# A change to a kernel

A Trainium2 kernel in Tile. Each change is traced through the code before it is run; then its result is given, and at the end why.

## The inputs

From the reference program:

~~~python
D_MODEL = 1024
BATCH = 1
SEQ = 256
DEPTH = 2
D_MIX = D_MODEL
HEAD_DIM = 64
RWKV_WIDTH = D_MIX // 2
RWKV_HEADS = RWKV_WIDTH // HEAD_DIM
MOBA_WIDTH = D_MIX - RWKV_WIDTH
MOBA_HEADS = MOBA_WIDTH // HEAD_DIM
DECAY_LORA = 64
ICLR_LORA = 64
GATE_LORA = 128
RWKV_PROJ = 3 * RWKV_WIDTH + DECAY_LORA + ICLR_LORA + GATE_LORA
MOBA_PROJ = 3 * MOBA_WIDTH
D_PROJ = RWKV_PROJ + MOBA_PROJ
LNX_EPS = 64e-5
MOBA_BLOCK = 256
MOBA_TOPK = 3
MOBA_Q_CHUNK = 16
REL_BUCKETS = 32
REL_MAX_DISTANCE = 1024
MEM_LEN = 256
XATTN_HEADS = 4
XATTN_HEAD_DIM = D_MODEL // XATTN_HEADS
D_FF = ((8 * D_MODEL // 3 + 127) // 128) * 128
FFN_RES_WEIGHT = 0.5
NORM_EPS = 1e-6
kernel_name = "hybrid_rwkv7_moba_macaron"
_drawn_inputs = setup_inputs
def setup_inputs(seed: int = 0) -> dict:
    key = jax.random.key(seed)
    ks = iter(jax.random.split(key, 40))
    f32 = jnp.float32
    def nrm(shape, scale):
        return scale * jax.random.normal(next(ks), shape, f32)
    def dense(fan_in, fan_out):
        return nrm((DEPTH, fan_in, fan_out), fan_in ** -0.5)
    def gain(n):
        return 1.0 + nrm((DEPTH, n), 0.02)
    W = RWKV_WIDTH
    return {
        "x": nrm((BATCH, SEQ, D_MODEL), 1.0),
        "mem": nrm((BATCH, MEM_LEN, D_MODEL), 1.0),
        "rel_bias": nrm((MOBA_HEADS, REL_BUCKETS), 0.5),
        "final_norm_g": 1.0 + nrm((D_MODEL,), 0.02),
        "ffn1_norm_g": gain(D_MODEL),
        "ffn1_w_in": dense(D_MODEL, 2 * D_FF),
        "ffn1_w_out": dense(D_FF, D_MODEL),
        "mix_norm_g": gain(D_MODEL),
        "w_mix_in": dense(D_MODEL, D_PROJ),
        "w_mix_out": dense(D_MIX, D_MODEL),
        "rwkv_mu": jax.random.uniform(next(ks), (DEPTH, RWKV_PROJ), f32),
        "rwkv_w0": jnp.linspace(-6.0, -1.0, W, dtype=f32)[None, :] + nrm((DEPTH, W), 0.1),
        "rwkv_w_up": nrm((DEPTH, DECAY_LORA, W), 0.5 * DECAY_LORA ** -0.5),
        "rwkv_a0": nrm((DEPTH, W), 0.1),
        "rwkv_a_up": dense(ICLR_LORA, W),
        "rwkv_g_up": dense(GATE_LORA, W),
        "rwkv_k_k": 0.85 + nrm((DEPTH, W), 0.02),
        "rwkv_k_a": 1.0 + nrm((DEPTH, W), 0.02),
        "rwkv_r_k": nrm((DEPTH, RWKV_HEADS, HEAD_DIM), 0.1),
        "rwkv_ln_g": gain(W),
        "rwkv_ln_b": nrm((DEPTH, W), 0.02),
        "xattn_norm_g": gain(D_MODEL),
        "mem_norm_g": gain(D_MODEL),
        "xattn_w_q": dense(D_MODEL, D_MODEL),
        "xattn_w_kv": dense(D_MODEL, 2 * D_MODEL),
        "xattn_w_o": dense(D_MODEL, D_MODEL),
        "ffn2_norm_g": gain(D_MODEL),
        "ffn2_w_in": dense(D_MODEL, 2 * D_FF),
        "ffn2_w_out": dense(D_FF, D_MODEL),
    }
def setup_inputs(seed=0):
    import zlib
    import numpy as np
    out = dict(_drawn_inputs(seed))
    spreads = {}
    factors = {'final_norm_g': 3.007,
     'ffn1_norm_g': 4.018,
     'rwkv_w_up': 2.992,
     'rwkv_a0': 2.693,
     'rwkv_k_k': 8.0,
     'rwkv_k_a': 4.998,
     'rwkv_ln_g': 5.605,
     'rwkv_ln_b': 5.243,
     'xattn_norm_g': 8.0,
     'mem_norm_g': 8.0,
     'ffn2_norm_g': 5.361}
    for name, (base, spread) in spreads.items():
        noise = np.random.default_rng([zlib.crc32(name.encode()), seed]).standard_normal(out[name].shape)
        drawn = base * np.exp(spread * noise) if base else spread * noise
        out[name] = jnp.asarray(drawn.astype(out[name].dtype))
    for name, factor in factors.items():
        out[name] = (out[name] * factor).astype(out[name].dtype)
    return out
~~~

## The kernel

This version passes the check below. Parts that the changes do not touch are left out, as marked.

~~~python
import math
from functools import partial
from itertools import islice
from contextlib import ExitStack, nullcontext
import concourse.bass as bass
import concourse.tile as tile
from concourse import mybir
FT = mybir.dt.float32
FR = mybir.dt.float32r
I32 = mybir.dt.int32
AF = mybir.ActivationFunctionType
OP = mybir.AluOpType
AX = mybir.AxisListType
D = 1024
S = 256
L = 2
DFF = 2816
NB = DFF // 256
KT = D // 128
CH = 64
NCH = S // CH
NORM_EPS = 1e-6
LNX_EPS = 64e-5
DECAY_C = math.exp(-0.5)
NEG = -1e30
XA, XBB, XY = 1.3, 0.0, 1.2
XI, XM, XC, XG = 1.0, 2.6, 1.2, 1.0
SQ = 3
AF_, AO = (7, 5), (3, 3)
HN, HM = 2, ("square", "scaled")
TURN = 5
CU = {"b": 1, "ffn": 1, "out": 1, "tail": 2, "a": 2, "q": 2, "qk": 1, "v": 1, "w": 1}
RS = -0.5 * (3.0 / 8.0) ** 3
WB = 5
HEAP = {"e": 15, "xn": 4, "kv": 2, "sv": 2, "mo": 6, "ym": 2}
SMALL = {"k1": 6, "k2": 4, "k3": 2, "k4": 4, "n16": 4, "n8": 4, "n1": 6, "nr": 4}
BANKS = {"acc": 4, "tr": 2, "pm": 2}
G_FFN1, G_MIX, G_XA, G_MEM, G_FFN2 = 0, 8, 16, 24, 32
P_MU, P_W0, P_A0, P_KK, P_KA, P_RK, P_LNG, P_LNB = 40, 54, 58, 62, 66, 70, 74, 78
NPAR = 82
C_ID, C_MB, C_MK, C_HT, C_IND, C_SCAN, C_HB, C_HM, C_TM, C_PAR = 0, 128, 256, 384, 512, 640, 896, 1024, 1028, 1032
NCON = 1034
def body(tc, ctx, I, out):
    nc = tc.nc
    cons = ctx.enter_context(tc.tile_pool(name="cons", bufs=1))
    wp = ctx.enter_context(tc.tile_pool(name="wp", bufs=1))
    hp = ctx.enter_context(tc.tile_pool(name="hp", bufs=1))
    sp = ctx.enter_context(tc.tile_pool(name="sp", bufs=1))
    ps = ctx.enter_context(tc.tile_pool(name="ps", bufs=1, space=bass.MemoryType.PSUM))
    dr = ctx.enter_context(tc.tile_pool(name="dr", bufs=1, space=bass.MemoryType.DRAM))
    V = nc.vector
    A = nc.scalar
    count = [0]
    loads = []
    marks, hold = {}, []
    def nm(p):
        count[0] += 1
        return f"{p}{count[0]}"
    def H(shape, dt=FT, name="h", tag="e"):
        return hp.tile(shape, dt, name=nm(name), tag=tag, bufs=HEAP[tag])
    def SM(shape, dt=FT, name="s", tag="sm"):
        return sp.tile(shape, dt, name=nm(name), tag=tag, bufs=SMALL.get(tag, 8))
    def BANK(tag):
        return ps.tile([128, 512], FT, name=nm(tag), tag=tag, bufs=BANKS[tag])
    def tt(out_, a, b, op):
        return V.tensor_tensor(out=out_, in0=a, in1=b, op=op)
    def stt(out_, a, s, b, op0, op1):
        V.scalar_tensor_tensor(out_, a, s, b, op0=op0, op1=op1)
    def copy(out_, in_, **k):
        return A.activation(out_, in_, AF.Copy, **k)
    def split(hi, lo, src, behind=()):
        copy(hi, src)
        with after(behind):
            tt(lo, src, hi.bitcast(FT), OP.subtract)
    def in_two(z):
        return z[:, 0:256], z[:, 256:512]
    def after(ins):
        return tc.issue_after(ins[0]) if ins else nullcontext()
    def mm(o, a, b, start=True, stop=True):
        return nc.tensor.matmul(o, a, b, start=start, stop=stop, skip_group_check=True).ins
    def mm3(o, a, b, first, last):
        mm(o, a[0], b[0], first, False)
        mm(o, a[0], b[1], False, False)
        return mm(o, a[1], b[0], False, last)
    def load(src, cuts, heap=False):
        raw = wp.tile([128, 2048], FT, name=nm("raw"), tag="raw", bufs=2)
        loads.append(nc.sync.dma_start(raw, src).ins)
        halves, pieces = [], []
        for i in range(2):
            if heap:
                hi, lo = (H([128, 1024], FR, "wb") for _ in range(2))
            else:
                hi, lo = (wp.tile([128, 1024], FR, name=nm(t), tag=t, bufs=WB) for t in ("whi", "wlo"))
# ... lines 94 to 99 left out
    def unit(src, cuts, heap=False, behind=(), low=()):
        halves, pieces = preload.pop() if preload else load(src, cuts, heap)
        with ExitStack() as st:
            if hold and hold.pop():
                for m in HM:
                    st.enter_context(tc.issue_after(marks[m]))
            for i, z in enumerate(pieces):
                with after(behind if 2 * i >= len(pieces) else []):
                    split(*z, low)
        return halves
    def rsqrt(v, n, tag):
        r = SM([128, n], name="rs", tag=tag)
        t = SM([128, n], name="rt", tag=tag)
        V.tensor_scalar(r.bitcast(I32), v.bitcast(I32), -0.5, float(0x5F3759DF), op0=OP.mult, op1=OP.add)
        def square():
            if n == 1:
                stt(t, r, v, r, OP.mult, OP.mult)
            else:
                tt(t, r, r, OP.mult)
                tt(t, t, v, OP.mult)
        square()
        stt(t, t, -10.0 / 3.0, t, OP.add, OP.mult)
        stt(r, t, 5.0, r, OP.add, OP.mult)
        square()
        stt(r, t, -3.0 * (8.0 / 3.0) ** 2, r, OP.add, OP.mult)
        return r
    x = [cons.tile([128, D], FT, name=f"x{t}") for t in range(2)]
    con = cons.tile([128, NCON], FT, name="con")
    par = cons.tile([128, L, NPAR], FT, name="par")
    nc.scalar.dma_start(par[:, 0, 0:8], I["params"][:, 0, 0:8])
    ident = con[:, C_ID:C_ID + 128]
    omu = cons.tile([128, L, 14], FT, name="omu")
    aux = cons.tile([128, L, 12], FT, name="aux")
    def constants(i):
        with tc.issue_after(loads[-1]):
            c = slice(128 + 227 * i, min(355 + 227 * i, NCON))
            nc.sync.dma_start(con[:, c], I["consts"][:, c])
    def aux_params():
        with tc.issue_after(loads[-1]):
            nc.sync.dma_start(par[:, 0, 8:NPAR], I["params"][:, 0, 8:NPAR])
            nc.sync.dma_start(par[:, 1, :], I["params"][:, 1, :])
        V.tensor_scalar(omu, par[:, :, P_MU:P_MU + 14], -1.0, 1.0, op0=OP.mult, op1=OP.add)
        V.tensor_scalar(aux[:, :, 0:4], par[:, :, P_KK:P_KK + 4], -RS, None, op0=OP.mult)
        V.tensor_scalar(aux[:, :, 4:8], par[:, :, P_KA:P_KA + 4], -1.0, None, op0=OP.mult)
        V.tensor_scalar(aux[:, :, 8:12], par[:, :, P_LNG:P_LNG + 4], RS, None, op0=OP.mult)
    def norm_rows(xt):
        ss = SM([128, 2], name="ss", tag="n2")
        for n in range(2):
            junk = SM([128, 512], name="junk", tag="k2")
            marks["square"] = A.activation(junk, xt[:, n * 512:(n + 1) * 512], AF.Square, scale=1.0 / 32.0,
                                           accum_out=ss[:, n:n + 1]).ins
        v = SM([128, 1], name="v", tag="n1")
        V.tensor_scalar(v, ss[:, 0:1], ss[:, 1:2], NORM_EPS, op0=OP.add, op1=OP.add)
        return rsqrt(v, 1, "n1")
    def spread(rs):
        p = BANK("tr")
        for t, r in enumerate(rs):
            rb = SM([128, 128], name="rb", tag="k1")
            V.tensor_scalar(rb, r.to_broadcast([128, 128]), RS, None, op0=OP.mult)
            nc.tensor.transpose(p[:, t * 128:(t + 1) * 128], rb, ident)
        rT = H([128, S], name="rT", tag="mo")
        copy(rT, p[:, 0:S])
        return rT
    def norm_T(xt, put):
        r = norm_rows(xt)
        rows = [SM([128, 512], name="xs", tag="k2") for _ in range(2)]
        for n, xs in enumerate(rows):
            marks["scaled"] = V.tensor_scalar(xs, xt[:, n * 512:(n + 1) * 512], r, RS, op0=OP.mult,
                                              op1=OP.mult).ins
        def turn(behind):
            for n, xs in enumerate(rows):
                p = BANK("tr").rearrange("p (k t) -> p k t", k=4)
                with after(behind):
                    for k in range(4):
                        nc.tensor.transpose(p[:, k, :], xs[:, k * 128:(k + 1) * 128], ident)
                put(n, p)
        return turn
    def XT(tag="xn"):
        return [H([128, 2, 2, S], FR, "xt", tag) for _ in range(4)]
    def tok(xT, k, t):
        return tuple(xT[k // 2][:, k % 2, i, t * 128:(t + 1) * 128] for i in range(2))
    def feat(xT, k):
        return tuple(xT[k // 2][:, k % 2, i, :] for i in range(2))
    def put_pair(xT, j, src):
        split(xT[j][:, :, 0, :], xT[j][:, :, 1, :], src)
    def normed(g):
        xT = []
        def do(t, later=False):
            if not xT:
                xT.extend(XT())
            def put(n, p):
                for k in range(4):
                    kk = 4 * n + k
                    hi, lo = tok(xT, kk, t)
                    copy(hi, p[:, k, :], scale=g[:, kk:kk + 1])
                    stt(lo, p[:, k, :], g[:, kk:kk + 1], hi.bitcast(FT), OP.mult, OP.subtract)
            turn = norm_T(x[t], put)
            return turn if later else turn([])
        return xT, do
    def proj_b(xT, ws):
        ws = [tuple(a.rearrange("p (k n) -> p k n", k=2) for a in h) for h in ws]
        acc = []
        for t in range(2):
            acc.append(BANK("acc"))
            for k in range(KT):
                mm3(acc[t], tok(xT, k, t), tuple(a[:, k % 2, :] for a in ws[k // 2]),
                    k == 0, k == KT - 1)
            yield acc[t]
    ready = []
    def ahead(src, u):
        if u == 0:
            ready.clear()
        ready.extend(unit(src[u], CU["b"], True))
    def col_a(acc, xT, w):
        w = tuple(a.rearrange("p (k m) -> p k m", k=KT) for a in w)
        for k in range(KT):
            mm3(acc, tuple(a[:, k, :] for a in w), feat(xT, k), k == 0, k == KT - 1)
    def proj_a(xT, src, cuts, low=()):
        acc = BANK("acc").rearrange("p (c t) -> p c t", c=2)
        for c, w in enumerate(unit(src, cuts, low=low)):
            col_a(acc[:, c, :], xT, w)
        return acc
    def proj_out(lhs, src, nk, scale, post, following=None, split_tail=False):
        acc = [[BANK("acc") for _ in range(2)] for _ in range(2)]
        nu = nk // 2
        def do(w, k, t, n):
            return mm3(acc[t][n], lhs(k, t), tuple(a[:, n * 512:(n + 1) * 512] for a in w),
                       k == 0, k == nk - 1)
# ... lines 228 to 241 left out
        for t in range(2):
            early = 2 * t if split_tail or following is not None else 0
            steps = [(n, i) for i in range(early) for n in range(2)]
            steps += [(n, i) for n in range(2) for i in range(early, 4)]
            for m, (n, i) in enumerate(steps):
                with after([done] if apart and t and m == 0 else []):
                    done = do(w[i], nk - 4 + i, t, n)
                if turn and m == TURN:
                    turn([done])
                if i == 3:
                    xs = x[t][:, n * 512:(n + 1) * 512]
                    if scale:
                        stt(xs, acc[t][n], scale[t], xs, OP.mult, OP.add)
                    else:
                        tt(xs, acc[t][n], xs, OP.add)
            turn = post(t, apart and t == 0)
            if t and following is not None:
                hold[:] = [1] * HN
            yield
    def run(gen):
        for _ in gen:
            pass
    def ffn(xT, w_in, w_out, post, following, early=None, first=None, scale=None):
        early = early or {}
        hT = [None] * (DFF // 256)
        def put_h(j, i, p):
            if hT[j] is None:
                hT[j] = H([128, 2, 2, S], FR, "hT")
            split(hT[j][:, i, 0, :], hT[j][:, i, 1, :], p)
        p = BANK("tr").rearrange("p (k t) -> p k t", k=2)
        for t, acc in enumerate(first or proj_b(xT, ready)):
            h = SM([128, 256], name="h", tag="k1")
            A.activation(h, acc[:, 0:256], AF.Silu, **({"scale": scale[0][t]} if scale else {}))
# ... lines 275 to 279 left out
        for j in range(2, DFF // 128):
            sums = []
            for half_ in unit(w_in[j], CU["ffn"]):
# ... lines 283 to 289 left out
                copy(z, acc[:, S:2 * S])
                tt(z, acc[:, 0:S], z, OP.add)
                if scale and not sums:
                    tt(z, z, scale[1], OP.mult)
# ... lines 294 to 302 left out
    def memory():
# ... lines 304 to 306 left out
        for i in range(19):
            j, n = i % 8, i % 8 // 4
            with tc.issue_after(loads[-1]):
                if i < 8:
                    c = slice(j % 4 * 256, j % 4 * 256 + 256)
# ... lines 312 to 327 left out
    def mem_load(l):
        if l == 0:
            return mems
        m = [H([128, 4, S], name="memT", tag="sv") for _ in range(2)]
        for n in range(2):
            nc.gpsimd.dma_start(m[n].rearrange("p c t -> p (c t)"), scr_mem[n])
        return m
    def mem_operand(m):
        mT = XT()
        for j in range(4):
            src = m[j // 2][:, 2 * (j % 2):2 * (j % 2) + 2, :]
            copy(mT[j][:, :, 0, :], src)
            marks["memory" if j else "first"] = tt(mT[j][:, :, 1, :], src, mT[j][:, :, 0, :].bitcast(FT), OP.subtract).ins
        return mT
    def xattn(l, xT, kTf, vx, post, following):
        v, vgen = vx
        kT = XT("e")
        for j in range(4):
            with after([marks["chunk", 1]]):
                put_pair(kT, j, kTf[j // 2][:, 2 * (j % 2):2 * (j % 2) + 2, :])
        qT = XT("e")
        oT = [None] * 4
        P_ = {}
        def scores(h):
            put_pair(qT, h, proj_a(xT, I["w_q"][l, h], CU["q"], () if h else [marks["scaled"]]))
            s = BANK("pm").rearrange("p (t m) -> p t m", t=2)
            for t in range(2):
# ... lines 355 to 390 left out
        og = proj_out(lambda k, t: tok(oT, k, t), I["w_o"][l], KT, None, post, following)
        next(og)
        mixv(3)
        run(og)
    scr_t = dr.tile([8, 384], FT, name="scr_t")
    scr_b = dr.tile([128, 8 * 384], FT, name="scr_b")
    table = []
    def bias_load():
        oh = SM([32, S], name="oh", tag="k2")
        rel = SM([32, 8], name="rel", tag="n16")
        table.extend((rel, oh))
        with tc.issue_after(loads[-1]):
            nc.sync.dma_start(oh, I["onehot"])
            nc.sync.dma_start(rel, I["rel_t"])
    def moba_bias():
        rel, oh = table
        u = SM([8, 384], name="u", tag="k2")
        V.memset(u[:, 256:384], NEG)
        p = BANK("pm")
        mm(p[0:8, 0:S], rel, oh)
        copy(u[:, 0:S], p[0:8, 0:S], scale=8.0)
        nc.gpsimd.dma_start(scr_t, u)
    def bias_copies(i):
        t = scr_t[:, :]
        with tc.issue_after(loads[-1]):
            nc.gpsimd.dma_start(scr_b[16 * i:16 * i + 16],
                                bass.AP(tensor=t.tensor, offset=t.offset, ap=[[0, 16], [1, 8 * 384]]))
    def moba(qT, kT, v, yT):
# ... lines 419 to 421 left out
        def load_bias(p):
            if p < 4:
                bias[p] = SM([128, 2, S], name="bp", tag="k3")
                nc.gpsimd.dma_start(bias[p], bass.AP(
                    tensor=scr.tensor, offset=scr.offset + 2 * p * 384 + 127,
                    ap=[[8 * 384 - 1, 128], [384, 2], [1, S]]))
# ... lines 428 to 430 left out
        def scores(p):
# ... lines 432 to 439 left out
            for e in range(2):
# ... lines 441 to 443 left out
                for t in range(2):
                    V.tensor_tensor_reduce(lg[:, cols[t]], s[e][:, cols[t]], bias[p][:, e, 128 * (1 - t):S],
                                           -0.125, -NEG, OP.add, OP.min, m[:, t:t + 1])
                    A.activation(lg[:, cols[t]], lg[:, cols[t]], AF.Exp, bias=m[:, t:t + 1], scale=-1.0,
                                 accum_out=z[:, t:t + 1])
# ... lines 449 to 452 left out
        def turned(p):
            lg = probs.pop(p)
            q = [BANK("acc")[:, 0:384].rearrange("p (k t) -> p k t", k=3) for _ in range(2)]
            for e in range(2):
                for k in range(3):
                    nc.tensor.transpose(q[e][:, k, :], lg[e][:, k * 128:(k + 1) * 128], ident)
            pT = [SM([128, 3, 128], name="mpT", tag="k4") for _ in range(2)]
            for e in range(2):
                copy(pT[1 - e], q[1 - e])
            pTs[p] = pT
        def values(p):
            pT = pTs.pop(p)
            o = BANK("acc")
            for t in range(2):
                for k in range(t + 1):
                    for e in range(2):
                        h = 2 * p + e
                        mm(o[half(e), t * 128:(t + 1) * 128], v[k][:, h * 64:h * 64 + 64],
                           pT[e][:, t + k, :], k == 0, k == t)
            split(yT[0][:, p, :], yT[1][:, p, :], o[:, 0:S])
# ... lines 473 to 480 left out
    scr_mem = dr.tile([2, 128, D], FT, name="scr_mem")
    UA = cons.tile([128, 16, 32], FT, name="UA")
    nc.gpsimd.memset(UA, 0.0)
    def half(e):
        return slice(e * 64, e * 64 + 64)
    def rwkv(l, xT, yT):
        P = lambda c, p: par[:, l, c + p:c + p + 1]
        X = lambda c, p: aux[:, l, c + p:c + p + 1]
        f2 = lambda z: z.rearrange("p c t -> p (c t)")
        ch = lambda z: z.rearrange("p c (n t) -> p c n t", n=NCH)
        pv = lambda z, cp: ch(z)[:, :, 2 * cp:2 * cp + 2, :].rearrange("p c n t -> p n c t")
        quads = [slice(32 * b, 32 * b + 32) for b in range(4)]
        ups = H([128, 1024], name="ups")
        nc.gpsimd.dma_start(ups, I["ups"][l])
        def shifted(u, dst):
            acc = proj_a(xT, I["w_mixa"][l, u], CU["a"])
            for c in range(2):
                ct = 2 * u + c
                copy(dst[:, c, :], acc[:, c, :], scale=omu[:, l, ct:ct + 1])
                stt(dst[:, c, 1:S], acc[:, c, 0:S - 1], P(P_MU, ct), dst[:, c, 1:S], OP.mult, OP.add)
        wa = SM([128, 2, S], name="wa", tag="k2")
        shifted(0, wa)
# ... lines 503 to 516 left out
                             bias=P((P_W0, P_A0)[which], p))
        for j in range(2):
            ac = BANK("acc").rearrange("p (c t) -> p c t", c=2)
            for c in range(2):
                p = 2 * j + c
                mm(ac[:, c, :], ups[:, 512 + p * 128:512 + (p + 1) * 128], wa[:, 1, :])
            for c in range(2):
                V.tensor_scalar(G1[:, :, 2 * j + c, :], ac[:, c, :].rearrange("p (n t) -> p n t", n=2),
                                X(8, 2 * j + c), None, op0=OP.mult)
            copy(g[:, 2 * j:2 * j + 2, :], ac)
        shifted(2, k[:, 2:4])
        kk = H([128, 4, S], name="kk")
        sq = H([128, 4, S], name="sq")
        for p in range(4):
            V.tensor_scalar(kk[:, p, :], k[:, p, :], X(0, p), None, op0=OP.mult)
        A.activation(sq, kk, AF.Square, scale=1.0 / RS)
        Lc = H([128, 4, S], name="Lc")
        for p in range(4):
            V.tensor_tensor_scan(Lc[:, p, :], con[:, C_SCAN:C_SCAN + S], sg[:, p, :], 0.0,
                                 op0=OP.mult, op1=OP.add)
        G = H([128, 4, S], name="G")
        A.activation(G, Lc, AF.Exp, scale=-DECAY_C)
        Gi = H([128, 4, S], name="Gi")
        A.activation(Gi, Lc, AF.Exp, scale=DECAY_C)
        shifted(3, r[:, 0:2])
        def by_head(z):
            o = BANK("pm")[:, 0:64]
            for p in range(4):
                for n in range(NCH):
                    mm(o[quads[n]], con[:, C_IND + 32 * p:C_IND + 32 * p + 32], z[:, p, n * 64:n * 64 + 64],
                       p == 0, p == 3)
            return o
        def spread_heads(o, z, tiles=C_HM):
            tt(o, z[:, None, :].to_broadcast([128, 4, 64]),
               con[:, tiles:tiles + 4, None].to_broadcast([128, 4, 64]), OP.mult)
        def of_heads(z, halves=C_HB, tag="tr"):
            o = [BANK((tag, "pm")[n % 2])[:, 0:256].rearrange("p (c t) -> p c t", c=4) for n in range(NCH)]
            for n in range(NCH):
                mm(o[n], con[quads[n], halves:halves + 128], z[quads[n]])
            return o
        pn = by_head(sq)
        nv = SM([128, 64], name="nv", tag="k1")
        V.tensor_scalar(nv, pn, 1e-24, None, op0=OP.max)
        rn = rsqrt(nv, 64, "k1")
        rh = SM([128, 4, 64], name="rh", tag="k1")
        spread_heads(rh, rn)
        km = H([128, 4, S], name="km")
        for p in range(4):
            A.activation(km[:, p, :], a[:, p, :], AF.Identity, bias=X(4, p), scale=P(P_KA, p))
        stt(f2(km), f2(km), 1.0, f2(k), OP.add, OP.mult)
        shifted(4, r[:, 2:4])
        for n, z in enumerate(of_heads(rh)):
            tt(ch(kk)[:, :, n, :], z, ch(kk)[:, :, n, :], OP.mult)
        stt(f2(a), f2(a), -1.0, f2(kk), OP.mult, OP.mult)
        shifted(5, v[:, 0:2])
        uc = lambda e: slice(e * 64, e * 64 + 64)
        dc = lambda e: slice((1 - e) * 64, (1 - e) * 64 + 64)
        BK = [H([128, 2, 4, 128], name="BK") for _ in range(2)]
        for cp in range(2):
            tt(BK[cp][:, :, :, 0:64], pv(a, cp), pv(Gi, cp), OP.mult)
            tt(BK[cp][:, :, :, 64:128], pv(km, cp), pv(Gi, cp), OP.mult)
        BV = km
        for p in range(4):
            stt(BV[:, p, :], r[:, p, :], P(P_RK, p), km[:, p, :], OP.mult, OP.mult)
        ZL = [[None, None] for _ in range(2)]
        for cp in range(2):
            two = lambda z: ch(z)[:, :, 2 * cp:2 * cp + 2, :]
            tt(two(kk)[:, :, :, 1:64], two(kk)[:, :, :, 1:64], two(G)[:, :, :, 0:63], OP.mult)
            tt(two(r), two(r), two(G), OP.mult)
            for e in range(2):
                hs = half(e)
                ZL[e][cp] = H([128, 2, 4, 128], name="ZL")
                copy(ZL[e][cp][hs, :, :, uc(e)], pv(kk, cp)[hs])
                copy(ZL[e][cp][hs, :, :, dc(e)], pv(r, cp)[hs])
        shifted(6, v[:, 2:4])
        yield XA
        yield XBB
        XB = [H([128, 2, 4, 128], name="XB") for _ in range(2)]
        BT = [H([128, 2, 4, 128], name="BT") for _ in range(2)]
        UD = SM([128, 16, 4, 4, 2], name="UD", tag="k2")
        pxs = [None] * NCH
        for c in range(NCH):
            cp, cc = divmod(c, 2)
            for d in range(2 if cc == 0 else 0):
                pxs[c + d] = [BANK(("pm", "tr")[d]).rearrange("p (c t) -> p c t", c=4) for _ in range(2)]
                for p in range(4):
                    for e in (1, 0):
                        hs = half(e)
                        for i in range(2):
                            mm(pxs[c + d][i][half(e ^ i), p, :], BK[cp][hs, d, p, half(i)], ZL[e][cp][hs, d, p, :])
            tt(XB[cp][:, cc], pxs[c][0], con[:, None, C_MB:C_MB + 128].to_broadcast([128, 4, 128]), OP.mult)
            for e in range(2):
                ho = half(1 - e)
                tt(ZL[e][cp][ho, cc], pxs[c][1][ho], con[ho, None, C_MK:C_MK + 128].to_broadcast([64, 4, 128]),
                   OP.mult)
            yield 2 * XY
            if cc:
                for b in range(4):
                    c0 = (b // 2) * 64 + (b % 2) * 32
                    z = XB[cp][quads[b], :, :, c0:c0 + 32]
                    copy(UD[quads[b], :, 2 * cp:2 * cp + 2].rearrange("p i n c b -> p (n c) b i"),
                         z.rearrange("p n c (b i) -> p (n c) b i", b=2))
                    r16 = slice(32 * b, 32 * b + 16)
                    nc.gpsimd.tensor_copy(UA[r16, cp * 8:cp * 8 + 8, 16:32],
                                          z[0:16, :, :, 16:32].rearrange("p n c t -> p (n c) t"))
        yield None
        UT = SM([128, 16, 2, 16], name="UT", tag="k2")
        V.transpose(UT.rearrange("p i b j -> p (i b j)"), UD.rearrange("p i n c b -> p (i n c b)"))
        both = SM([128, 512], name="both", tag="k2")
        ub, mb = (z.rearrange("p (a b) -> p a b", a=16) for z in in_two(both))
        ud, md = (z.rearrange("p (x r) -> p x r", x=2)[:, :, c:c + 128].rearrange(
            "p x (a b) -> p x a b", a=8)[:, :, :, c:c + 8] for z, c in ((both[:, 0:272], 0), (both[:, 240:512], 8)))
        par2 = [con[:, C_PAR + i:C_PAR + i + 1] for i in range(2)]
        ubT = ub.rearrange("p i j -> p j i")
        V.tensor_scalar(ubT, UT[:, :, 0, :], par2[0], None, op0=OP.mult)
        stt(ubT, UT[:, :, 1, :], par2[1], ubT, OP.mult, OP.add)
        nc.gpsimd.memset(both[:, 256:512], 0.0)
        nc.gpsimd.memset(both[:, 256:512:17], 1.0)
        for c in range(NCH - 1):
            cp, cc = divmod(c, 2)
            pb = BANK(("tr", "pm")[cc]).rearrange("p (c t) -> p c t", c=4)
            for p in range(4):
                nc.tensor.transpose(pb[:, p, :], BK[cp][:, cc, p, :], ident)
            copy(BT[cp][:, cc, :, 0:64], pb[:, :, 0:64])
            for e in range(2):
                copy(BT[cp][half(1 - e), cc, :, 64:128], pb[half(e), :, 64:128])
        for i in range(6, -1, -1):
            n = 7 - i
            if n == 1:
                V.tensor_copy(md[:, :, 7, 6], ud[:, :, 6, 7])
                continue
            pr = SM([128, 2, n, n], name="pr", tag="k1")
            with after([marks["memory"]] if n == 2 else []):
                tt(pr, md[:, :, i + 1:8, i + 1:8],
                   ud[:, :, i, None, i + 1:8].to_broadcast([128, 2, n, n]), OP.mult)
            V.tensor_reduce(md[:, :, i + 1:8, i], pr, axis=AX.X, op=OP.add)
            yield 2 * XI
        lo, hi = slice(0, 8), slice(8, 16)
        pr = SM([128, 8, 8, 8], name="pr", tag="k2")
        um2 = SM([128, 8, 8], name="um2", tag="k1")
        tt(pr, mb[:, hi, None, hi].to_broadcast([128, 8, 8, 8]),
           ub[:, None, lo, hi].to_broadcast([128, 8, 8, 8]), OP.mult)
        V.tensor_reduce(um2, pr, axis=AX.X, op=OP.add)
        yield 2 * XI
        pr = SM([128, 8, 8, 8], name="pr", tag="k2")
        tt(pr, um2[:, :, None, :].to_broadcast([128, 8, 8, 8]),
           mb[:, lo, lo].rearrange("p l c -> p c l")[:, None, :, :].to_broadcast([128, 8, 8, 8]), OP.mult)
        V.tensor_reduce(mb[:, hi, lo], pr, axis=AX.X, op=OP.add)
        M, W2 = (SM([128, 16, 32], name=n, tag="k2") for n in ("M", "W2"))
        for z, zz in ((mb.rearrange("p a b -> p b a"), M), (mb, W2)):
            ex = SM([128, 16, 2, 16], name="ex", tag="k2")
            for b in range(2):
                V.tensor_scalar(ex[:, :, b, :], z, par2[b], None, op0=OP.mult)
            marks["inverse"] = V.transpose(zz.rearrange("p n (b i) -> p i n b", b=2), ex.rearrange("p i b j -> p (i b j)")).ins
        W = H([128, 16, 64], name="W")
        for e in range(2):
            nc.gpsimd.memset(W[e * 64 + 32:e * 64 + 64, :, 0:32], 0.0)
        SV = []
        pvt = []
        def values(c):
            if c >= NCH:
                return
            sv = H([128, 4, 2, 2, 64], name="SV", tag="sv")
            t, f = divmod(c, 2)
            if f == 0:
                pvt[:] = [BANK("tr").rearrange("p (c t) -> p c t", c=4)]
                for p in range(4):
                    nc.tensor.transpose(pvt[0][:, p, :], v[:, p, t * 128:(t + 1) * 128], ident)
            for e in range(2):
                copy(sv[half(1 - e), :, e, :, :],
                     f2(pvt[0])[half(f), 256 - 256 * e:512 - 256 * e].rearrange(
                         "p (c t) -> p c t", c=4)[:, :, None, :].to_broadcast([64, 4, 2, 64]))
            SV.append(sv)
        values(0)
        for e in range(2):
            nc.gpsimd.memset(SV[0][half(e), :, e, 0, :], 0.0)
        hq = [slice(e * 64, e * 64 + 32) for e in range(2)]
        hr = [slice(e * 64 + 32, e * 64 + 64) for e in range(2)]
        def inverse(cp):
            ix = slice(cp * 8, cp * 8 + 8)
            at = lambda i: cp * 8 + i
            T1, TB = (SM([128, 8, 32], name=n, tag="k1") for n in ("T1", "TB"))
            p1 = BANK("tr")[:, 0:256].rearrange("p (c t) -> p c t", c=8)
            for i in range(8):
                for q in quads:
                    mm(p1[q, i, :], UA[q, at(i), :], M[q, at(i), :])
            copy(T1, p1)
            yield XM
            p2, p3 = (z.rearrange("p (c t) -> p c t", c=8) for z in in_two(BANK("tr")))
            for i in range(8):
                for q in hq:
                    mm(p3[q, i, :], W2[q, at(i), :], T1[q, i, :])
            for q in hq:
                marks["half"] = tt(M[q, ix, :], p3[q], M[q, ix, :], OP.add).ins
            yield XM
            for i in range(8):
                for q in quads:
                    mm(p2[q, i, :], T1[q, i, :], W2[q, at(i), :])
            for z, c in ((hr, slice(32, 64)), (hq, slice(0, 32))):
                for q in z:
                    tt(W[q, ix, c], p2[q], W2[q, ix, :], OP.add)
            p4 = BANK("tr")[:, 0:256].rearrange("p (c t) -> p c t", c=8)
            for i in range(8):
                for e in (1, 0):
                    mm(p4[hr[e], i, :], XB[cp][hq[e], i // 4, i % 4, e * 64 + 32:e * 64 + 64],
                       M[hq[e], at(i), :])
            for e in range(2):
                copy(TB[hr[e]], p4[hr[e]])
            yield XM
            p5 = BANK("tr")[:, 0:256].rearrange("p (c t) -> p c t", c=8)
            for i in range(8):
                for e in (1, 0):
                    mm(p5[hq[e], i, :], TB[hr[e], i, :], W[hr[e], at(i), 32:64])
            for e in range(2):
                copy(W[hq[e], ix, 32:64], p5[hq[e]])
            yield XM
        levels = inverse(0)
        first = next(levels)
        with after([marks["inverse"]]):
            ph = by_head(BV)
        bh = SM([128, 4, 64], name="bh", tag="k1")
        spread_heads(bh, ph, C_TM)
        yield first
        values(1)
        for n, z in enumerate(of_heads(bh, C_HT, "acc")):
            tt(ch(BV)[:, :, n, :], z, ch(v)[:, :, n, :], OP.mult)
        yield next(levels)
        with after([marks["half"]]):
            for p in range(4):
                stt(BV[:, p, :], BV[:, p, :], P(P_LNB, p), g[:, p, :], OP.add, OP.mult)
        yield from levels
        second = inverse(1)
        ys, half_y = [], []
        def chunk(c):
            cp, cc = divmod(c, 2)
            pz = BANK("pm").rearrange("p (c e t) -> p c e t", c=4, e=2)
            sv = SV[c]
            def from_state(part):
                for p in range(4):
                    for e in (1, 0):
                        o = half(e ^ part)
                        mm(pz[o, p, part, :], ZL[e][cp][:, cc, p, o], sv[:, p, e, 0, :], part == 0 and p == 0,
                           False)
            from_state(0)
            from_state(1)
            R = SM([128, 4, 64], name="R", tag="k1")
            marks["chunk", c] = V.tensor_copy(R, pz[:, :, 0, :]).ins
            if c:
                values(c + 1)
            yield XC
            pa = BANK("pm").rearrange("p (s c t) -> p s c t", s=2, c=4)
            for p in range(4):
                for e in range(2):
                    mm(pa[half(e), 0, p, :], W[half(e), c * 4 + p, :], R[half(e), p, :])
            copy(sv[half(0), :, 0, 1, :], pa[half(0), 0])
            V.tensor_copy(sv[half(1), :, 1, 1, :], pa[half(1), 0])
            yield XC
            if c < NCH - 1:
                for p in range(4):
                    for e in (1, 0):
                        mm(pa[half(e), 1, p, :], BT[cp][:, cc, p, half(e)], sv[:, p, e, 1, :])
                ge = ch(G)[:, :, c, 63:64].to_broadcast([128, 4, 64])
                st = SM([128, 4, 64], name="st", tag="k1") if c else None
                for e in range(2):
                    hs = half(e)
                    src = pa[hs, 1]
                    if c:
                        tt(st[hs], src, sv[hs, :, e, 0, :], OP.add)
                        src = st[hs]
                    tt(SV[c + 1][hs, :, e, 0, :], src, ge[hs], OP.mult)
            for p in range(4):
                for e in (1, 0):
                    mm(pz[half(1 - e), p, 1, :], XB[cp][half(e), cc, p, dc(e)], sv[half(e), p, e, 1, :],
                       False, True)
            if cc == 0:
                half_y[:] = [SM([128, 2, 4, 64], name="y", tag="k2")]
            y = half_y[0]
            copy(y[:, cc], pz[:, :, 1, :])
            if cc == 0:
                if c:
                    finish(0)
                yield XC
                return
            y = y.rearrange("p n c t -> p (n c) t")
            mu = SM([128, 8], name="mu", tag="n8")
            V.tensor_reduce(mu, y, axis=AX.X, op=OP.add, negate=True)
            stt(y, mu[:, :, None].to_broadcast([128, 8, 64]), 1.0 / 64.0, y, OP.mult, OP.add)
            y2 = SM([128, 8, 64], name="y2", tag="k2")
            A.activation(y2, y, AF.Square, scale=0.125)
            va = SM([128, 8], name="va", tag="n8")
            V.tensor_reduce(va, y2, axis=AX.X, op=OP.add)
            V.tensor_scalar(va, va, LNX_EPS, None, op0=OP.add)
            rv = rsqrt(va, 8, "n8")
            ys.append((y, rv))
            yield XC
        def finish(cp):
            y, rv = ys.pop()
            tt(y, y, rv[:, :, None].to_broadcast([128, 8, 64]), OP.mult)
            yf = SM([128, 4, 128], name="yf", tag="k2")
            py = BANK("tr").rearrange("p (c t) -> p c t", c=4)
            for q in range(2):
                for i in range(2):
                    nc.tensor.transpose(py[:, 2 * q + i, :], y[:, i * 4 + 2 * q:i * 4 + 2 * q + 2, :], ident)
            tt(yf.rearrange("p (h q) (i t) -> p (q i) h t", h=2, i=2), py.rearrange("p c (h t) -> p c h t", h=2),
               G1[:, cp].rearrange("p (h q) (i t) -> p (q i) h t", h=2, i=2), OP.mult)
            tt(yf, yf, BV[:, :, cp * 128:cp * 128 + 128], OP.add)
            split(yT[cp][0], yT[cp][1], yf)
        for c in range(NCH):
            for w in chunk(c):
                if c < 2:
                    next(second, None)
                    w *= 2
                yield w
        finish(1)
    def mix(l, xT, post):
        mv = [H([128, 512], name="mv", tag="mo") for _ in range(2)]
        for t, acc in enumerate(proj_b(xT, ready)):
            copy(mv[t], acc)
        ym = (H([128, 4, S], FR, "yh", "ym"), H([128, 4, S], FR, "yl", "ym"))
        yr = [[H([128, 4, 128], FR, "yr", "mo") for _ in range(2)] for _ in range(2)]
        kT = []
        v = []
        def v_block(mT, n):
            v.append([H([128, 2, 512], FR, "v") for _ in range(2)])
            acc = [BANK(("acc", "pm")[n]) for _ in range(2)]
            for u in range(2):
                for i, w in enumerate(unit(I["w_v"][l, 2 * n + u], CU["vw"[n]],
                                          behind=() if n or u else [marks["first"]])):
                    w = tuple(a.rearrange("p (k n) -> p k n", k=2) for a in w)
                    for t in range(2):
                        for j in range(2):
                            k = 4 * u + 2 * i + j
                            mm3(acc[t], tok(mT, k, t), tuple(a[:, j, :] for a in w), k == 0, k == KT - 1)
                    yield 2.6
            for t in range(2):
                split(v[n][t][:, 0, :], v[n][t][:, 1, :], acc[t])
        def lhs(k, t):
            if k < 4:
                return tuple(a[:, k, t * 128:(t + 1) * 128] for a in ym)
            return tuple(a[:, k - 4, :] for a in yr[t])
        og = proj_out(lhs, I["w_mixo"][l], KT, None, post, split_tail=True)
        def pieces(xT, src, dst):
            acc = BANK("acc").rearrange("p (c t) -> p c t", c=2)
            for c, w in enumerate(unit(src, CU["qk"])):
                col_a(acc[:, c, :], xT, w)
                if c:
                    copy(dst, acc)
                yield 2.6
        q, k = ([H([128, 2, S], name="mqk", tag="mo") for _ in range(2)] for _ in range(2))
        memT = mem_load(l)
        att = moba(q, k, mv, ym)
        next(att)
        def early():
            for j in range(2):
                for i, z in enumerate((q, k)):
                    yield from pieces(xT, I["w_mixa"][l, 7 + 2 * i + j], z[j])
        def late(mT):
            kT.extend(H([128, 4, S], name="kT", tag="kv") for _ in range(2))
            for u in range(4):
                yield from pieces(mT, I["w_k"][l, u], kT[u // 2][:, 2 * (u % 2):2 * (u % 2) + 2, :])
        def others(mT):
            yield from v_block(mT, 0)
            ks = late(mT)
            yield from islice(ks, 4)
            for w in att:
                yield w
                yield from islice(ks, 1)
            yield from ks
            for _ in islice(og, 2):
                yield 5.2
        fill = early()
        due = 0.0
        for w in rwkv(l, xT, yr):
            if w is None:
                run(fill)
                mT = mem_operand(memT)
                fill = others(mT)
                due = 0.0
            else:
                due += w
                while due > 0:
                    due -= next(fill, 1e9)
        run(fill)
        run(og)
        return kT, (v, lambda: run(v_block(mT, 1)))
    norms = [(l, g) for l in range(L) for g in (G_FFN1, G_MIX, G_XA, G_FFN2)]
    ops = [normed(par[:, l, g:g + 8]) for l, g in norms]
    def last(t, later=False):
        r = norm_rows(x[t])
        o = H([128, D], name="o")
        for n in range(2):
            s = slice(n * 512, (n + 1) * 512)
            tt(o[:, s], x[t][:, s], gf[:, s], OP.mult)
        for c, w, d in ((0, 320, nc.sync), (640, 384, nc.scalar), (320, 320, nc.sync)):
            s = slice(c, c + w)
            if d is nc.scalar:
                copy(o[:, s], o[:, s], scale=r)
            else:
                V.tensor_scalar(o[:, s], o[:, s], r, None, op0=OP.mult)
            d.dma_start(out[0, t * 128:(t + 1) * 128, s], o[:, s])
    ops.append((None, last))
    xT0 = XT()
    def start():
        warm, lut = (SM([128, 128], name=n, tag="k3") for n in ("warm", "lut"))
        V.memset(warm, 0.0)
        nc.gpsimd.memset(lut[:, 0:1], 0.0)
        A.activation(lut[:, 0:1], lut[:, 0:1], AF.Silu)
        pw = BANK("pm")
        for _ in range(9):
            mm(pw[:, 0:128], warm, warm)
        g = par[:, 0, G_FFN1:G_FFN1 + 8]
        first = []
        for k in range(6):
            first.append(H([128, 768], name="first", tag=("ym", "kv", "sv")[k // 2]))
            if k:
                nc.sync.dma_start(first[k], I["first"][:, k])
            else:
                nc.sync.dma_start(first[k][:, 512:768], I["first"][:, k, 512:768])
                nc.sync.dma_start(first[k][:, 0:512], I["first"][:, k, 0:512])
        raw = wp.tile([128, 2048], FT, name=nm("raw"), tag="raw", bufs=2)[:, 0:1536]
        nc.sync.dma_start(raw, I["first"][:, 6:8].rearrange("p k n -> p (k n)"))
        first += [raw[:, i * 768:(i + 1) * 768] for i in range(2)]
        preload.append(load(I["w_f1i"][0, 2], CU["ffn"]))
        for t in range(2):
            nc.sync.dma_start(x[t], I["x"][t])
        nc.scalar.dma_start(con[:, C_ID:C_ID + 128], I["consts"][:, C_ID:C_ID + 128])
        acc = [BANK("acc") for _ in range(2)]
        for k in range(KT):
            if k % 2 == 0:
                w = [wp.tile([128, 2, 512], FR, name=nm(t), tag=t, bufs=WB) for t in ("whi", "wlo")]
# ... lines 947 to 964 left out
    steps = memory()
    early = {j: [partial(next, steps)] for j in range(3, 22)}
    for j, f in ((3, aux_params), (6, bias_load), (9, moba_bias)):
        early[j].append(f)
# ... lines 969 to 986 left out
def _consts(np):
# ... lines 988 to 994 left out
    for e in range(2):
        for p in range(4):
            c[e * 64:e * 64 + 64, C_IND + 32 * p + 2 * p + e] = 1.0
            c[2 * p + e::32, C_HB + e * 64:C_HB + e * 64 + 64] = 1.0
            c[2 * p + e::32, C_HM + p] = 1.0
            c[2 * p + e::32, C_HT + p % 2 * 64:C_HT + p % 2 * 64 + 64] = 1.0
            c[2 * p + e::32, C_TM + 2 * (1 - e) + p // 2] = 1.0
    c[:, C_SCAN:C_SCAN + S] = (np.arange(S) % CH != 0).astype(np.float32)
# ... lines 1003 to 1005 left out
def _onehot(np):
    n = np.arange(255, -1, -1)
    nf = np.maximum(n, 1).astype(np.float32)
    large = 16 + (np.log(nf / np.float32(16)) / np.float32(math.log(64.0)) * np.float32(16)).astype(np.int32)
    b = np.where(n < 16, n, np.minimum(large, 31))
    return (np.arange(32)[:, None] == b[None, :]).astype(np.float32)
def _layout(np, z):
    z = {k: np.asarray(v) for k, v in z.items()}
    def k_rows(w, kt, n):
        l, k, _ = w.shape
        return np.ascontiguousarray(
            w.reshape(l, k // (128 * kt), kt, 128, n).transpose(0, 1, 3, 2, 4)).reshape(l, -1, 128, kt * n)
    def col_pairs(w):
        l, _, n = w.shape
        return np.ascontiguousarray(
            w.reshape(l, KT, 128, n // 256, 2, 128).transpose(0, 3, 2, 4, 1, 5)).reshape(l, n // 256, 128, 2048)
    def blocks(w):
        l, _, n = w.shape
        w = w.reshape(l, 2, 4, 128, n // 512, 512).transpose(0, 4, 1, 3, 2, 5)
        return np.ascontiguousarray(w).reshape(l, n // 256, 128, 2048)
    def gate_up(w):
        g, u = w[:, :, :DFF], w[:, :, DFF:]
        first = blocks(np.concatenate([g[:, :, :256], u[:, :, :256]], 2))
        rest = np.stack([g[:, :, 256:].reshape(L, D, -1, 128), u[:, :, 256:].reshape(L, D, -1, 128)], 3)
        return np.concatenate([first, col_pairs(rest.reshape(L, D, -1))], 1)
    def first_block(x, w):
        w = np.concatenate([w[:, :256], w[:, DFF:DFF + 256]], 1).reshape(KT, 128, 512).transpose(1, 0, 2)
        return np.ascontiguousarray(np.concatenate([w, x.reshape(S, KT, 128).transpose(2, 1, 0)], 2))
    wi = z["w_mix_in"]
    W = 512
# ... lines 1036 to 1044 left out
    def cols(a):
        return a.reshape(L, -1, 128).transpose(0, 2, 1)
# ... lines 1047 to 1076 left out
def kernel(**inputs):
# ... lines 1078 to 1082 left out
    I = {k[3:-5]: nc.dram_tensor(k, a.shape, mybir.dt.from_np(a.dtype), kind="ExternalInput").ap()
         for k, a in arrays.items()}
    out = nc.dram_tensor("out_0_dram", (1, S, D), FT, kind="ExternalOutput").ap()
    with tile.TileContext(nc) as tc:
        with ExitStack() as ctx:
            body(tc, ctx, I, out)
    r = run_bass_kernel_spmd(nc, [arrays], core_ids=[0])
    return r.results[0]["out_0_dram"]
~~~

## The check

Each version is built for the chip and then run in the instruction-level simulator with its race detector on. The run must end, and the outputs must be finite and agree with the reference within bounds. A version can fail by a data race, a semaphore race, a deadlock, NaN or inf, wrong values, a read of memory that it has not written, or a refusal by the build. The simulator fills memory that was never written with NaN and refuses most reads of bytes that still belong to an earlier tile. Tile gives a tile its slot at its first write; tiles of one tag take their slots in the order in which the code first writes them, while other ready work may be reordered; a deadlock over slots is found when the kernel is built.

## Change 1, to the kernel above

~~~diff
--- before.py
+++ after.py
@@ -714,7 +714,7 @@
                     mm(p2[q, i, :], T1[q, i, :], W2[q, at(i), :])
             for z, c in ((hr, slice(32, 64)), (hq, slice(0, 32))):
                 for q in z:
-                    tt(W[q, ix, c], p2[q], W2[q, ix, :], OP.add)
+                    marks["w"] = tt(W[q, ix, c], p2[q], W2[q, ix, :], OP.add).ins
             p4 = BANK("tr")[:, 0:256].rearrange("p (c t) -> p c t", c=8)
             for i in range(8):
                 for e in (1, 0):
@@ -738,10 +738,13 @@
         spread_heads(bh, ph, C_TM)
         yield first
         values(1)
-        for n, z in enumerate(of_heads(bh, C_HT, "acc")):
-            tt(ch(BV)[:, :, n, :], z, ch(v)[:, :, n, :], OP.mult)
+        bonus = of_heads(bh, C_HT, "acc")
         yield next(levels)
         with after([marks["half"]]):
+            for n, z in enumerate(bonus):
+                tt(ch(BV)[:, :, n, :], z, ch(v)[:, :, n, :], OP.mult)
+        yield next(levels)
+        with after([marks["w"]]):
             for p in range(4):
                 stt(BV[:, p, :], BV[:, p, :], P(P_LNB, p), g[:, p, :], OP.add, OP.mult)
         yield from levels
~~~

### Trace

1. Hunks.
- Hunk 1: the `tt` into `W[q, ix, c]` now records `marks["w"]`. The instruction is unchanged.
- Hunk 2a: `of_heads(bh, C_HT, "acc")` stays in place, kept as `bonus`: four PSUM tiles, tags acc, pm, acc, pm.
- Hunk 2b: the four `tt` into `ch(BV)[:, :, n, :]` move behind the second `next(levels)`, under `after([marks["half"]])`.
- Hunk 2c: a third `yield next(levels)` is added, and the four `stt` on `BV` move under `after([marks["w"]])`.

2. Are the marks set before use? `first = next(levels)` runs to yield 1 (T1). The second `next` sets `marks["half"]`. The third runs p2, the W adds, p4 and TB, and sets `marks["w"]` to the last add (hq[1], columns 0:32). `tt` returns the object, so `.ins` works. `yield from levels` runs the p5 section. Yields: first, 2, 3, 4, four XM as before. The filler advances 2.6 per yield at the same points.

3. Data order on BV. `by_head(BV)` reads it, the bonus `tt` overwrites it, the `stt` updates it, `finish` reads it. Program order is kept: `tt` is traced before `stt`. `v` and `g` have no writer in the moved span. Values are the same.

4. PSUM lifetime. The bonus banks now stay live across one yield, in which `next(fill)` runs. Tags: `(tag, "pm")[n % 2]` gives n=0,2 on acc (4 slots), n=1,3 on pm (2 slots). Both pm slots are held by bonus 1 and 3 until the moved `tt` read them. Those wait on `marks["half"]`, the add `tt(M[q, ix, :], p3[q], ...)`. That needs the p3 matmuls, bank "tr", which need W2, T1 and a tr slot.

5. What is the filler doing? After `yield None`, `due = 0` and `fill = others(mT)`. Yields: i=6 hits `continue`; i=5..0 give 6 × 2.0, then one more 2.0: total 14.0. `v_block(mT, 0)` yields 2.6 per half, 2 units × 2 halves = 4 (`load` builds halves over `range(2)`; lines 94 to 99 are left out). Running `due`: 2→-0.6 (pull 1), 1.4→-1.2 (2), 0.8→-1.8 (3), 0.2→-2.4 (4), -0.4 (none), 1.6→-1.0 (5), 1.0→-1.6 (6). Pull 5 finishes v_block, with its splits freeing two acc banks, and does K piece u=0 c=0. Pull 6 does u=0 c=1 with `copy(dst, acc)`.

6. Next yields. `yield first`: 1.0→-1.6, pull 7, u=1 c=0, one acc bank opened. Then `values(1)` and the bonus matmuls: acc live is 1 + 2 = 3. `next(levels)` traces p3 and the half adds. Yield: pull 8, u=1 c=1, same bank, then `copy`. No new PSUM tile is taken while the bonus banks are held. If rounding moved a pull, the margins (0.2 smallest) exceed float error.

7. After that the bonus `tt` are traced. At the third yield, pull 9 is the first `for w in att` step, which may take pm or acc banks. Its readers-before, the bonus `tt`, precede it in trace order. The body of `scores` in moba is partly left out, as is what `next(att)` first did.

8. Can a slot cycle form? Bonus 1 and 3 need pm slots from earlier tiles: `ph` (read by `spread_heads`), and `pb` for c=1 (read by copies into BT). Both readers are traced earlier and do not depend on bonus. Bonus release needs half ← p3 ← tr slot. Tr tiles in order: pb0, pb2, pvt, p1, p2/p3, p4. The p2/p3 bank needs pvt or p1 released: p1 by `copy(T1, p1)`, pvt by `values(1)` copies into SV[1]. Neither touches pm or acc. The "sv" slot for SV[1] is unchanged by the diff. Every new edge points to an instruction traced earlier, so the chain ends.

9. The `stt` wait on `marks["w"]`: W add ← p2 matmuls ← T1, W2, the bank already owned. That add does not read BV. `BV` and `g` ("e" tiles) are last touched by the `stt` one section later; `BV` lives until `finish` regardless. `g` lives across pull 9 longer. New "e" tiles there would come from moba; the printed moba lines use SM and BANK tiles and `yT`. K pieces use wp tiles. Heap pressure does not grow on the printed lines.

10. VectorE neighbours. Bonus `tt`: one PSUM input `z`, one SBUF input, starting at partition 0. The `stt`: `BV`, `g`, scalar all at partition 0. No split-quadrant inputs arise. The bonus banks are their own tiles, written by TensorE and read by VectorE through tracked dependencies; row-tile matmuls `quads[n]` each keep a separate bank.

11. Weighing. The riskiest new feature is holding both pm banks and two acc banks across one yield. The filler there is the second half of `pieces`, whose `acc = BANK("acc")` was opened before, and `marks["half"]` depends only on tr banks. No race, stale read or cycle follows from the printed lines. The version should pass; the residual risk is a slot deadlock from unseen moba code.

Verdict before the run: it passes the check (chance of passing: 88 in 100).

### Result

The version deadlocked.

~~~text
DeadlockException: Deadlock detected!
Tile W532_3234 (needed by I-3235, InstMemset from kernel.py::673) is waiting for a slot of tag 'e' of pool 'hp' (bufs=15); all of that tag's slots are held by BT459_2709, BT460_2710, G1393_2212, G409_2324, XB457_2707, XB458_2708, ZL441_2591, ZL442_2594, ZL443_2599, ZL444_2602, g392_2211, km422_2426, rkv383_2141, v498_3064, v499_3065.
Tile bp1648_10159 (needed by I-10160, InstDMACopy from kernel.py::425) is waiting for a slot of tag 'k3' of pool 'sp' (bufs=2); all of that tag's slots are held by bp1442_8620, bp1623_10006.
Tile whi723_4450 (needed by I-4454, InstActivation from kernel.py::70) is waiting for a slot of tag 'whi' of pool 'wp' (bufs=5); all of that tag's slots are held by whi675_4254, whi677_4256, whi680_4268, whi682_4270, whi721_4448.
Tile raw731_4519 (needed by I-4520, InstDMACopy from kernel.py::87) is waiting for a slot of tag 'raw' of pool 'wp' (bufs=2); all of that tag's slots are held by raw720_4446, raw725_4480.
If the tiles on a line above must be live at the same time, raise bufs= for their tag or give some of them another tag.
  line 1089, in kernel: with tile.TileContext(nc) as tc:
~~~

## Trying a fix

The first line names the fault: `W532_3234`, first written by the memset at 673, finds all 15 slots of tag 'e' held, among them `g392_2211`. Last use of `g` is the final `stt` on `BV`. Change 1 puts those `stt` under `after([marks["w"]])`, and that mark is an add into `W[q, ix, c]`. So W's slot needs `g` released, `g` needs the `stt`, the `stt` need the add, and the add needs W. Before, `marks["half"]` ended the chain: that add writes M from `p3` and never touches W. The `bp1648`, `whi723` and `raw731` lines, traced later, are likely downstream. A repair can let the `stt` run without W; `marks["half"]` supplies that where they now stand. A sixteenth slot would cost space. No other printed mark closes such a loop.

~~~diff
--- before.py
+++ after.py
@@ -745,5 +745,5 @@
                 tt(ch(BV)[:, :, n, :], z, ch(v)[:, :, n, :], OP.mult)
         yield next(levels)
-        with after([marks["w"]]):
+        with after([marks["half"]]):
             for p in range(4):
                 stt(BV[:, p, :], BV[:, p, :], P(P_LNB, p), g[:, p, :], OP.add, OP.mult)
~~~

The four `stt` now need only `BV`, `g` and the bonus products, all reachable from `p3`, T1 and M without W, so `g` can free the slot W takes. They stay one section later in the trace, behind the first moba step, whose left-out lines could take a bank or an 'e' slot. The message shows no PSUM tag waiting, which favours the held bonus banks. `marks["w"]` stays recorded but unread. A second hidden deadlock is the main risk. Chance of passing: 88 in 100.

The patched version passed the check.

The run confirms that ordering the `stt` behind `marks["half"]` lets the build finish and the check pass; the patched version was not run on a chip. The patch cures the fault for the check. It gives up only the wait on the W add, and `marks["w"]` is left unread. "need only `BV`, `g` and the bonus products" omits `P(P_LNB, p)` and the add behind `marks["half"]`. Raising `HEAP["e"]` is untested.

## Why change 1 failed

The rule comes from the message and the code: a tile frees its slot only after its last use, so that use may not be ordered behind work that needs the slot. Before the change the `stt` queued behind an add into `M`, which needs nothing of `W`.

On a chip. The build stops while the instructions are being ordered, so no program exists and nothing reaches a chip.

The trace in hindsight. Step 9 went wrong: "`g` lives across pull 9 longer. New "e" tiles there would come from moba", then "Heap pressure does not grow on the printed lines." It looked only for tiles traced during the longer life of `g`. It missed `W = H([128, 16, 64], name="W")`, tag "e", traced earlier but still without a slot. It checked that the `W` add "does not read BV", not that it needs a slot `g` holds.

Step 8's closer, "Every new edge points to an instruction traced earlier, so the chain ends", draws a conclusion that does not follow: the new edges do point back, but a slot wait can point forward, at a reader traced later. Step 6's "No new PSUM tile is taken while the bonus banks are held" is true of the filler's pull, but not of the whole span: the second `next(levels)` takes the `p2`/`p3` bank, tag "tr", in that span. This was not the fault. No step counted live "e" tiles against `HEAP["e"] = 15`. BT, XB, ZL, G, G1, g, BV, likely v and two `v_block` tiles make 2+2+4+1+1+1+1+1+2 = 15, with `W` the sixteenth.

Step 11 looked for the residual risk in "unseen moba code", but the cycle runs through printed lines of `rwkv`. The PSUM concern of step 4 was not the fault: the patched version also holds the bonus banks across the yield.

To carry over. When an `issue_after` edge moves a tile's last reader behind an instruction that writes another tile of the same tag, or that depends on one, count that tag's live tiles against `bufs`. Check whether that other tile needs the slot the delayed reader would free.
